# A change to a kernel

A Trainium2 kernel in Tile. Each change is traced through the code before it is run; then its result is given, and at the end why.

## The inputs

From the reference program:

~~~python
D_MODEL = 2048
BATCH = 1
SEQ = 256
DEPTH = 1
MEM_LEN = 256
RMS_EPS = 1e-6
A_HEADS = 12
A_HEAD_DIM = 128
A_WIDTH = A_HEADS * A_HEAD_DIM
MOBA_BLOCK = 256
MOBA_TOPK = 3
MOBA_Q_CHUNK = 32
REL_BUCKETS = 32
REL_MAX_DIST = 128
B_HEAD_DIM = 64
B_WIDTH = 1536
B_HEADS = B_WIDTH // B_HEAD_DIM
DECAY_LORA = max(32, int(round(1.8 * math.sqrt(D_MODEL) / 32)) * 32)
AAA_LORA = DECAY_LORA
LNX_EPS = 64e-5
C_HEADS = 4
C_HEAD_DIM = 256
C_WIDTH = C_HEADS * C_HEAD_DIM
N_BRANCHES = 3
IN_SPLITS = (3 * A_WIDTH, A_WIDTH, 3 * B_WIDTH, B_WIDTH, DECAY_LORA, AAA_LORA, C_WIDTH, C_WIDTH, N_BRANCHES * D_MODEL)
IN_WIDTH = sum(IN_SPLITS)
kernel_name = 'hybrid_moba_rwkv7_mem_block'
_first_inputs = setup_inputs
_narrow_inputs = setup_inputs
~~~

The reference program's inputs, by name, type and shape:

~~~text
x: float32 [1, 256, 2048]
mem: float32 [1, 256, 2048]
rel_bias: float32 [32, 12]
norm_g: float32 [1, 2048]
mem_norm_g: float32 [1, 2048]
w_in: float32 [1, 2048, 20672]
rw_mu_r: float32 [1, 1536]
rw_mu_k: float32 [1, 1536]
rw_mu_v: float32 [1, 1536]
rw_mu_w: float32 [1, 96]
rw_mu_a: float32 [1, 96]
rw_w0: float32 [1, 1536]
rw_w_decay2: float32 [1, 96, 1536]
rw_a0: float32 [1, 1536]
rw_w_aaa2: float32 [1, 96, 1536]
rw_k_k: float32 [1, 1536]
rw_k_a: float32 [1, 1536]
rw_r_k: float32 [1, 24, 64]
rw_lnx_w: float32 [1, 1536]
rw_lnx_b: float32 [1, 1536]
w_mem_kv: float32 [1, 2048, 2048]
w_proj_a: float32 [1, 1536, 2048]
w_proj_b: float32 [1, 1536, 2048]
w_proj_c: float32 [1, 1024, 2048]
w_out: float32 [1, 2048, 2048]
final_norm_g: float32 [2048]
~~~

## The kernel

This version passes the check below.

~~~python
import math
from collections import deque
from contextlib import ExitStack
import numpy as np
import concourse.bass as bass
import concourse.tile as tile
from concourse import mybir
from concourse._compat import with_exitstack
FT = mybir.dt.float32
FR = mybir.dt.float32r
AF = mybir.ActivationFunctionType
OP = mybir.AluOpType
AX = mybir.AxisListType
T = 256
D = 2048
HA = 12
BW = 1536
NG = 6
KC = 4
CW = 256
NEG = -1.0e30
DECAY = -math.exp(-0.5)
def bucket_onehot():
    dist = 255 - np.arange(256)
    nf = np.maximum(dist, 16).astype(np.float32)
    large = 16 + (np.log(nf / np.float32(16)) / np.float32(math.log(8.0)) * np.float32(16)).astype(np.int32)
    b = np.where(dist < 16, dist, np.minimum(large, 31))
    return (np.arange(32)[:, None] == b[None, :]).astype(np.float32)
@with_exitstack
def tile_hybrid(ctx: ExitStack, tc: tile.TileContext, x, mem, rel_bias, norm_g, mem_norm_g, w_in,
                mu_r, mu_k, mu_v, mu_w, mu_a, w0, w_decay2, a0, w_aaa2, k_k, k_a, r_k, lnx_w, lnx_b,
                w_mem_kv, w_proj_a, w_proj_b, w_proj_c, w_out, final_norm_g, onehot, out):
    nc = tc.nc
    pe, act, dve, pool = nc.tensor, nc.scalar, nc.vector, nc.gpsimd
    const = ctx.enter_context(tc.tile_pool(name="const", bufs=1))
    big = ctx.enter_context(tc.tile_pool(name="big", bufs=1))
    wp = ctx.enter_context(tc.tile_pool(name="wp", bufs=1))
    stat = ctx.enter_context(tc.tile_pool(name="stat", bufs=2))
    psum = ctx.enter_context(tc.tile_pool(name="psum", bufs=1, space=bass.MemoryType.PSUM))
    dram = ctx.enter_context(tc.tile_pool(name="dram", bufs=1, space=bass.MemoryType.DRAM))
    ctx.enter_context(tc.manual_schedule())
    def ps_main():
        return psum.tile([128, 512], FT, name="pm", bufs=4)
    def ps_side():
        return psum.tile([128, 512], FT, name="psd", bufs=4)
    hT = big.tile([128, 16, 2, 256], FR, name="hT")
    ya = big.tile([128, 12, 256], FT, name="ya")
    yb = big.tile([128, 12, 256], FT, name="yb")
    p0 = ExitStack()
    xp = p0.enter_context(tc.tile_pool(name="xp", bufs=1))
    x_sb = xp.tile([128, 2, D], FT, name="x_sb")
    xv = x[0].rearrange("(t p) d -> p t d", p=128)
    for h in range(2):
        for t in range(2):
            cs = slice(h * D // 2, (h + 1) * D // 2)
            (nc.scalar if t else nc.sync).dma_start(x_sb[:, t, cs], xv[:, t, cs])
    ident = const.tile([128, 128], FT, name="ident")
    pool.memset(ident, 1.0)
    pool.affine_select(ident, ident, pattern=[[1, 128]], compare_op=OP.is_equal, fill=0.0,
                       base=0, channel_multiplier=-1)
    epsc = const.tile([128, 2], FT, name="epsc")
    pool.memset(epsc[:, 0:1], 1e-6)
    pool.memset(epsc[:, 1:2], 64e-5)
    warm = const.tile([128, 1], FT, name="warm")
    def load_sqrt():
        act.activation(warm, epsc[:, 0:1], AF.Sqrt)
    load_sqrt()
    def flat(ap):
        n = 1
        for s in ap.shape:
            n *= s
        return bass.AP(tensor=ap.tensor, offset=ap.offset, ap=[[128, n // 128], [1, 128]])
    PC = {}
    def load_params(which, tag, eng):
        prow = xp.tile([128, 128], FT, name="prow" + tag)
        if tag == "2":
            pool.memset(prow, 0.0)
        r0 = 0
        for nm, ap, n in which:
            if n:
                eng.dma_start(prow[r0:r0 + n, :], flat(ap))
            else:
                eng.dma_start(prow[r0:r0 + 1, 0:96], ap)
                n = 1
            PC[nm] = (tag, r0)
            r0 += n
        return prow
    par = {}
    def turn_params(prow, tag, n=128):
        p = ps_side()
        pe.transpose(p[:, 0:n], prow[0:n], ident[0:n, 0:n])
        par[tag] = const.tile([128, n], FT, name="par" + tag)
        dve.tensor_copy(par[tag], p[:, 0:n])
    def pcol(nm, i, n=128):
        tag, c = PC[nm]
        return par[tag][0:n, c + i:c + i + 1]
    prow1 = load_params((("g", norm_g, 16),), "1", pool)
    prow2 = load_params((("mur", mu_r, 12), ("muk", mu_k, 12), ("muv", mu_v, 12), ("a0", a0, 12),
                         ("kk", k_k, 12), ("ka", k_a, 12), ("rk", r_k, 12), ("lnb", lnx_b, 12), ("w0", w0, 12), ("mg", mem_norm_g, 16),
                         ("muw", mu_w, 0), ("mua", mu_a, 0)), "2", pool)
    def rsqrt_a(ss, n, scale, eps, tag):
        s = stat.tile([128, n], FT, name="rs_s" + tag)
        act.activation(s, ss, AF.Sqrt, scale=scale, bias=epsc[:, eps:eps + 1])
        v = stat.tile([128, n], FT, name="rs_v" + tag)
        dve.tensor_scalar(v, ss, scale, (1e-6, 64e-5)[eps], op0=OP.mult, op1=OP.add)
        return v, s
    def rsqrt_b(v, s, n, tag):
        r = stat.tile([128, n], FT, name="rs_r" + tag)
        dve.reciprocal(r, s)
        dve.tensor_tensor(s, r, r, OP.mult)
        dve.scalar_tensor_tensor(s, s, -0.5, v, op0=OP.mult, op1=OP.mult)
        dve.scalar_tensor_tensor(r, s, 1.5, r, op0=OP.add, op1=OP.mult)
        return r
    def turned(src, g_nm, dst, k):
        p = ps_side()
        pv = p.rearrange("p (a t c) -> p a t c", a=2, t=2)
        for a in range(2):
            for t in range(2):
                pe.transpose(pv[:, a, t], src[:, t, (k + a) * 128:(k + a + 1) * 128], ident)
        def fin():
            for a in range(2):
                g = pcol(g_nm, k + a)
                act.activation(dst[:, k + a, 0], two(p)[:, a], AF.Copy, scale=g)
            for a in range(2):
                g = pcol(g_nm, k + a)
                dve.scalar_tensor_tensor(dst[:, k + a, 1], two(p)[:, a], g, dst[:, k + a, 0].bitcast(FT),
                                         op0=OP.mult, op1=OP.subtract)
        return fin
    def norm_T(src, g_nm, dst, scr):
        ss = stat.tile([128, 2], FT, name="nt_ss")
        sp = stat.tile([128, 2, 2], FT, name="nt_sp")
        H = D // 2
        for h in range(2):
            for t in range(2):
                q = src[:, t, h * H:(h + 1) * H]
                if t:
                    dve.scalar_tensor_tensor(scr[:, t], q, 1.0, q, op0=OP.mult, op1=OP.mult, accum_out=sp[:, t, h:h + 1])
                else:
                    act.activation(scr[:, t], q, AF.Square, accum_out=sp[:, t, h:h + 1])
            yield 1
        dve.tensor_reduce(ss, sp, AX.X, OP.add)
        v, s = rsqrt_a(ss, 2, 1.0 / D, 0, "n")
        rstd = rsqrt_b(v, s, 2, "n")
        for h in range(2):
            cs = slice(h * H, (h + 1) * H)
            act.activation(src[:, 0, cs], src[:, 0, cs], AF.Copy, scale=rstd[:, 0:1])
            dve.tensor_scalar(src[:, 1, cs], src[:, 1, cs], rstd[:, 1:2], None, op0=OP.mult)
        yield 2
        for k in range(0, 16, 2):
            turned(src, g_nm, dst, k)()
            yield 1
    def split(dst, src):
        act.activation(dst[:, :, 0], src, AF.Copy)
        dve.tensor_tensor(dst[:, :, 1], src, dst[:, :, 0].bitcast(FT), OP.subtract)
    flags = {}
    lanes = []
    clock = [0]
    def add_lane(gen, rest=0):
        lanes.append([clock[0] + rest, gen])
    def later(rest, fn, *a):
        def g():
            fn(*a)
            yield 1
        add_lane(g(), rest)
    def step_lanes():
        clock[0] += 1
        for ln in list(lanes):
            if ln[0] > clock[0]:
                continue
            try:
                d = next(ln[1])
                ln[0] = clock[0] + (d or 1)
            except StopIteration:
                lanes.remove(ln)
    def force(*keys):
        n = 0
        while not all(k in flags for k in keys):
            step_lanes()
            n += 1
            assert n < 3000, (keys, "stuck")
    def drain():
        n = 0
        while lanes:
            step_lanes()
            n += 1
            assert n < 3000, "stuck"
    def wait(*keys):
        while not all(k in flags for k in keys):
            yield 1
    class Job:
        def __init__(self, w, c0, n, kt, a, evac, mode="fm", m=128, before=None, pre=None, add=dve):
            self.w, self.c0, self.n, self.kt, self.a = w, c0, n, kt, a
            self.evac, self.mode, self.m, self.before, self.pre, self.add = evac, mode, m, before, pre, add
    RAWA, SPA = 3, 3
    seq = []
    at = {"dma": 0, "split": 0}
    raws, wts = {}, {}
    def issue_dma():
        i = at["dma"]
        j, c = seq[i]
        r = wp.tile([128, KC, CW], FT, name="raw", bufs=RAWA)
        W = j.w.shape[-1]
        nc.sync.dma_start(r[:, :, 0:j.n], bass.AP(tensor=j.w.tensor, offset=j.w.offset + c * KC * 128 * W + j.c0,
                                                  ap=[[W, 128], [128 * W, KC], [1, j.n]]))
        raws[i] = r
        at["dma"] += 1
    def issue_split(eng=dve, hold=None):
        i = at["split"]
        j, c = seq[i]
        w = wp.tile([128, KC, 2, CW], FR, name="wt", bufs=SPA + 1)
        r = raws.pop(i)
        act.activation(w[:, :, 0, 0:j.n], r[:, :, 0:j.n], AF.Copy)
        def low():
            eng.tensor_tensor(w[:, :, 1, 0:j.n], r[:, :, 0:j.n], w[:, :, 0, 0:j.n].bitcast(FT), OP.subtract)
        if hold is None:
            low()
        else:
            hold.append(low)
        wts[i] = w
        at["split"] += 1
    def prefetch(i, lim):
        while True:
            if at["dma"] < len(seq) and at["dma"] - at["split"] < RAWA:
                issue_dma()
            elif at["split"] < min(at["dma"], i + SPA + 1, lim):
                issue_split()
            else:
                break
    def products(j, ps, f, c, w):
        a = j.a() if callable(j.a) else j.a
        for k in range(KC):
            kt = c * KC + k
            first, last = kt == 0, kt == j.kt - 1
            if j.mode == "fm":
                hi, lo = (w[:, k, x, f * j.m:(f + 1) * j.m] for x in range(2))
                both, top = a[:, kt].rearrange("p x n -> p (x n)"), a[:, kt, 0]
            else:
                hi, lo = (a[:, kt, x, f * 128:(f + 1) * 128] for x in range(2))
                both, top = w[:, k].rearrange("p x n -> p (x n)"), w[:, k, 0]
            if j is seq[-1][0]:
                for n, (l, r) in enumerate(((hi, w[:, k, 0]), (hi, w[:, k, 1]), (lo, w[:, k, 0]))):
                    pe.matmul(ps[:, 0:256], l, r, start=first and n == 0, stop=last and n == 2)
                continue
            pe.matmul(ps[0:j.m], hi, both, start=first, stop=last, skip_group_check=True)
            pe.matmul(ps[0:j.m, 256:512], lo, top, start=False, stop=last, skip_group_check=True)
    def take(j, ps, f):
        if f == 0:
            j.t = wp.tile([128, 2, 256], FT, name="et")
            j.dst, j.done = j.evac(j.t)
        t = j.t[0:j.m, f]
        act.activation(t, ps[0:j.m, 256:512], AF.Copy)
        if j.mode == "out":
            dve.tensor_tensor(j.dst[f], ps[:, 0:256], j.dst[f], OP.add)
            dve.tensor_tensor(j.dst[f], j.dst[f], t, OP.add)
        elif j.add is pool:
            act.activation(j.dst[f], ps[0:j.m, 0:256], AF.Copy)
            pool.tensor_tensor(j.dst[f], j.dst[f], t, OP.add)
        else:
            dve.tensor_tensor(j.dst[f], ps[0:j.m, 0:256], t, OP.add)
        if f == 1:
            j.done()
    kept = []
    def issue_mm(i):
        j, c = seq[i]
        if c == 0:
            if j.before:
                j.before()
            j.ps = [None, None]
        if j.pre:
            j.pre(c)
        end = c == j.kt // KC - 1
        w = wts.pop(i)
        if j is seq[-1][0]:
            kept.append(w)
            if c == 0:
                j.ps[0] = ps_main()
            products(j, j.ps[0], 0, c, w)
            if end:
                out_half(0, j.ps[0])
                ps = ps_main()
                for cc, ww in enumerate(kept):
                    products(j, ps, 1, cc, ww)
                out_half(1, ps)
            return
        for f in range(2):
            if c == 0:
                j.ps[f] = ps_main()
            products(j, j.ps[f], f, c, w)
            if end:
                take(j, j.ps[f], f)
    def two(p):
        return p.rearrange("p (a t) -> p a t", a=2)
    w_in2, wm2 = w_in[0], w_mem_kv[0]
    QA, KA, VA, ZA = 0, 1536, 3072, 4608
    RB, KB, VB, ZB = 6144, 7680, 9216, 10752
    LW, QC, ZC, GT = 12288, 12480, 13504, 14528
    E = {}
    p1 = ExitStack()
    def open_p1():
        nm = [0]
        rw = p1.enter_context(tc.tile_pool(name="rw", bufs=1))
        E["rw"] = rw
        for k, sh in (("GS", [128, 8, 4, 128]), ("XF", [128, 8, 128]), ("X64", [64, 8, 64]),
                      ("S", [128, 2, 128])):
            E[k] = rw.tile(sh, FT, name=k)
        pool.memset(E["GS"][64:128, :, :, 0:64], 0.0)
        for k in ("XF", "X64", "S"):
            pool.memset(E[k], 0.0)
        for k in ("lw", "la"):
            E[k] = rw.tile([96, 256], FT, name=k + "_t")
    msk = const.tile([128, 2, 128], FT, name="msk")
    ones = const.tile([128, 1], FT, name="ones")
    fd = dram.tile([HA, 385], FT, name="fd")
    def consts_lane():
        rb = xp.tile([32, HA], FT, name="rb")
        oh = xp.tile([32, 256], FT, name="oh")
        pool.dma_start(rb, rel_bias)
        pool.dma_start(oh, onehot)
        pool.memset(msk, 1.0)
        pool.affine_select(msk[:, 0], msk[:, 0], pattern=[[1, 128]], compare_op=OP.is_gt, fill=0.0,
                           base=0, channel_multiplier=-1)
        pool.affine_select(msk[:, 1], msk[:, 1], pattern=[[1, 128]], compare_op=OP.is_ge, fill=0.0,
                           base=0, channel_multiplier=-1)
        pool.tensor_copy(msk[64:128, :, 0:64], msk[64:128, :, 64:128])
        pool.memset(ones, 1.0)
        fb = xp.tile([HA, 385], FT, name="fb")
        pool.memset(fb[:, 256:385], NEG)
        yield 1
        turn_params(prow2, "2")
        for nm in ("a0", "w0"):
            c = PC[nm][1]
            dve.tensor_scalar(par["2"][:, c:c + 12], par["2"][:, c:c + 12], 0.5, None, op0=OP.mult)
        p = ps_side()
        pe.matmul(p[0:HA, 0:256], rb, oh, start=True, stop=True)
        dve.tensor_copy(fb[:, 0:256], p[0:HA, 0:256])
        pool.dma_start(fd, fb)
        yield 1
    def shift_lerp(dst, d, mu, done, m=128):
        raw = E["rw"].tile([128, 2, 257], FT, name="lraw")
        pool.memset(raw[0:m, :, 0:1], 0.0)
        def fin():
            for i in range(2):
                dve.scalar_tensor_tensor(dst[i], d[0:m, i], mu[i], raw[0:m, i, 1:257], op0=OP.mult, op1=OP.add)
            done()
        def got():
            pool.tensor_tensor(d[0:m], raw[0:m, :, 0:256], raw[0:m, :, 1:257], OP.subtract)
            later(2, fin)
        return [raw[0:m, i, 1:257] for i in range(2)], got
    def lora_evac(d):
        p0.close()
        open_p1()
        def done():
            act.activation(E["lw"], E["lw"], AF.Tanh)
            flags["lora"] = True
        return shift_lerp([E["lw"], E["la"]], d, [pcol("muw", 0, 96), pcol("mua", 0, 96)], done, m=96)
    St = {}
    def rkv_evac(g, nm, mu):
        def f(d):
            if g:
                force(("rkv_free", g - 1))
            t = E["rw"].tile([128, 2, 256], FT, name=nm)
            St[nm, g] = t
            def done():
                flags[nm, g] = True
            return shift_lerp([t[:, 0], t[:, 1]], d, [pcol(mu, 2 * g), pcol(mu, 2 * g + 1)], done)
        return f
    def silu_evac(g, nm, free):
        def f(t):
            if g:
                force((free, g - 1))
            z = E["rw"].tile([128, 2, 256], FT, name=nm)
            St[nm, g] = z
            def fin():
                dve.tensor_tensor(z, z, t, OP.mult)
                flags[nm, g] = True
            def got():
                later(2, act.activation, t, z, AF.Sigmoid)
                later(3, fin)
            return [z[:, 0], z[:, 1]], got
        return f
    def keep_evac(nm, g):
        def f(_):
            if g:
                force(("attn", g - 1))
            t = E["rw"].tile([128, 2, 256], FT, name=nm)
            St[nm, g] = t
            return [t[:, 0], t[:, 1]], lambda: later(1, lambda: flags.update({(nm, g): True}))
        return f
    def pairs_lane(g):
        rw = E["rw"]
        c0 = g * 256
        yield from wait("lora")
        if g:
            yield from wait(("decay_free", g - 1))
        wd = rw.tile([96, 256], FT, name="wd")
        wa = rw.tile([96, 256], FT, name="wa")
        pool.dma_start(wd, w_decay2[0][:, c0:c0 + 256])
        pool.dma_start(wa, w_aaa2[0][:, c0:c0 + 256])
        yield 3
        p = ps_side()
        sg = rw.tile([128, 2, 256], FT, name="sg")
        for q in range(2):
            pe.matmul(p[:, q * 256:(q + 1) * 256], wd[:, q * 128:(q + 1) * 128], E["lw"], start=True, stop=True)
        for q in range(2):
            act.activation(sg[:, q], p[:, q * 256:(q + 1) * 256], AF.Tanh, scale=0.5, bias=pcol("w0", 2 * g + q))
        yield 1
        dve.tensor_scalar(sg, sg, 0.5, 0.5, op0=OP.mult, op1=OP.add)
        p = ps_side()
        av = rw.tile([128, 2, 256], FT, name="av")
        for q in range(2):
            pe.matmul(p[:, q * 256:(q + 1) * 256], wa[:, q * 128:(q + 1) * 128], E["la"], start=True, stop=True)
        for q in range(2):
            act.activation(av[:, q], p[:, q * 256:(q + 1) * 256], AF.Tanh, scale=0.5,
                           bias=pcol("a0", 2 * g + q))
        ep = rw.tile([128, 2, 2, 129], FT, name="ep")
        en = rw.tile([128, 2, 2, 129], FT, name="en")
        pool.memset(ep[:, :, :, 0:1], 0.0)
        for q in range(2):
            for c in range(2):
                for t in (0, 64):
                    dve.tensor_tensor_scan(ep[:, q, c, 1 + t:65 + t], ones.to_broadcast([128, 64]),
                                           sg[:, q, c * 128 + t:c * 128 + t + 64], 0.0, OP.mult, OP.add)
        yield 2
        mid = rw.tile([128, 2, 2, 1], FT, name="mid")
        dve.tensor_copy(mid, ep[:, :, :, 64:65])
        dve.tensor_scalar(av, av, 0.5, 0.5, op0=OP.mult, op1=OP.add)
        dve.tensor_tensor(ep[:, :, :, 0:65], ep[:, :, :, 0:65], mid.to_broadcast([128, 2, 2, 65]), OP.subtract)
        act.activation(en, ep, AF.Exp, scale=-DECAY)
        act.activation(ep, ep, AF.Exp, scale=DECAY)
        yield 1
        yield from wait(("R", g), ("K", g))
        r, k = St.pop(("R", g)), St.pop(("K", g))
        kk = rw.tile([128, 2, 256], FT, name="kk")
        km = rw.tile([128, 2, 256], FT, name="km")
        for q in range(2):
            pr = 2 * g + q
            dve.tensor_scalar(kk[:, q], k[:, q], pcol("kk", pr), None, op0=OP.mult)
            dve.tensor_scalar(km[:, q], av[:, q], -1.0, pcol("ka", pr), op0=OP.add, op1=OP.mult)
        dve.scalar_tensor_tensor(km, km, 1.0, k, op0=OP.add, op1=OP.mult)
        sq = rw.tile([128, 2, 256], FT, name="sg")
        act.activation(sq, kk, AF.Square)
        AR = rw.tile([128, 2, 2, 2, 128], FT, name="AR", bufs=2)
        tok = rw.tile([128, 2, 4, 128], FT, name="tok", bufs=2)
        nb = rw.tile([128, 2, 2, 2], FT, name="nb", bufs=2)
        bs = rw.tile([128, 2, 2, 2], FT, name="bs", bufs=2)
        esc = rw.tile([128, 2], FT, name="esc", bufs=2)
        def c2(t):
            return t.rearrange("p q (c j) -> p q c j", c=2)
        dve.tensor_tensor(AR[:, :, :, 1], c2(r), ep[:, :, :, 1:129], OP.mult)
        yield 1
        for q in range(2):
            dve.scalar_tensor_tensor(r[:, q], r[:, q], pcol("rk", 2 * g + q), km[:, q], op0=OP.mult, op1=OP.mult)
        dve.tensor_tensor(AR[:, :, :, 0], c2(kk), ep[:, :, :, 0:128], OP.mult)
        dve.tensor_tensor(av, kk, av, OP.mult)
        if g:
            yield from wait(("gram", g - 1))
        yield 1
        BK = rw.tile([128, 2, 2, 320], FT, name="BK")
        dve.tensor_tensor(BK[:, :, :, 0:128], c2(av), en[:, :, :, 1:129], OP.mult)
        dve.tensor_tensor(BK[:, :, :, 192:320], c2(km), en[:, :, :, 1:129], OP.mult)
        act.activation(BK[:, :, :, 128:192], BK[:, :, :, 0:64], AF.Copy)
        dve.tensor_tensor(esc, ep[:, :, 0, 128], en[:, :, 1, 0], OP.mult)
        flags["decay_free", g] = True
        for t, o in ((sq, nb), (r, bs)):
            p = ps_side()
            pv = p.rearrange("p (c q t) -> p c q t", c=2, q=2)
            for c in range(2):
                for q in range(2):
                    pe.transpose(pv[:, c, q], t[:, q, c * 128:(c + 1) * 128], ident)
            dve.tensor_reduce(o.rearrange("p c q h -> p (c q h)"), p.rearrange("p (u v) -> p u v", u=8), AX.X, OP.add)
        dve.tensor_scalar(nb, nb, 1e-24, -1.0, op0=OP.max, op1=OP.mult)
        dve.reciprocal(nb, nb)
        yield 1
        yield from wait(("V", g))
        yield 1
        v = St.pop(("V", g))
        for q in range(2):
            p = ps_side()
            pv = p.rearrange("p (a c) -> p a c", a=4)
            for c in range(2):
                pe.transpose(pv[:, c], v[:, q, c * 128:(c + 1) * 128], ident)
            pe.transpose(pv[:, 2], BK[:, q, 0, 192:320], ident)
            pe.transpose(pv[:, 3], BK[:, q, 0, 0:128], ident)
            act.activation(tok[:, q, 0:3], pv[:, 0:3], AF.Copy)
            for h in range(2):
                dve.tensor_scalar(tok[:, q, 3, 64 * h:64 * h + 64], pv[:, 3, 64 * h:64 * h + 64],
                                  nb[:, 0, q, h:h + 1], None, op0=OP.mult)
        flags["rkv_free", g] = True
        add_lane(rw_lane(g, AR, BK, tok, nb, bs, esc))
        yield 1
    def rw_lane(g, AR, BK, tok, nb, bs, esc):
        LO, HI = slice(0, 64), slice(64, 128)
        rw, GS, XF, X64 = (E[k] for k in ("rw", "GS", "XF", "X64"))
        if g:
            yield from wait(("state_free", g - 1))
        for c in range(2):
            for q in range(2):
                pv = [ps_side()[:, 0:384].rearrange("p (w x t) -> p w x t", w=3, x=2) for h in range(2)]
                for w, k0, cc in ((0, 0, HI), (1, 192, HI), (2, 128, LO)):
                    for h in range(2):
                        rows = slice(64 * h, 64 * h + 64)
                        pe.matmul(pv[h][:, w], BK[rows, q, c, k0:k0 + 128], AR[rows, q, c, :, cc], start=True, stop=True)
                for h in range(2):
                    u = c * 4 + q * 2 + h
                    n = nb[:, c, q, h:h + 1]
                    dve.scalar_tensor_tensor(GS[:, u, 0:2, HI], pv[h][:, 0], n, msk[:, :, HI], op0=OP.mult, op1=OP.mult)
                    dve.tensor_tensor(GS[:, u, 2:4, HI], pv[h][:, 1], msk[:, :, HI], OP.mult)
                    dve.scalar_tensor_tensor(GS[LO, u, 0:2, LO], pv[h][LO, 2], n[LO], msk[LO, :, LO],
                                             op0=OP.mult, op1=OP.mult)
                    dve.tensor_tensor(GS[HI, u, 2:4, LO], pv[h][HI, 2], msk[HI, :, LO], OP.mult)
                yield 1
        flags["gram", g] = True
        S = E["S"]
        halves = [slice(64 * h, 64 * h + 64) for h in range(2)]
        def from_v(c, AY):
            p = ps_side()
            pv = p.rearrange("p (q n) -> p q n", q=2)
            for q in range(2):
                if c:
                    pe.matmul(pv[:, q], S[:, q], AR[:, q, 1].rearrange("p x t -> p (x t)"), start=True, stop=False,
                              skip_group_check=True)
                for h, rows in enumerate(halves):
                    pe.matmul(pv[rows, q], tok[:, q, c, rows],
                              GS[:, c * 4 + 2 * q + h, 2:4].rearrange("p x t -> p (x t)"), start=(c == 0), stop=True,
                              skip_group_check=True)
            act.activation(AY, p.rearrange("p (q x t) -> p q x t", q=2, x=2), AF.Copy)
        def turn_a(AY, W):
            p = ps_side()
            for q in range(2):
                pe.transpose(p[:, q * 128:q * 128 + 128], AY[:, q, 0], ident)
            act.activation(W[:, 0], p[:, 0:256].rearrange("p (i v) -> p i v", i=4), AF.Copy)
        d1 = dram.tile([4, 8, 32, 32], FT, name="d1", bufs=2)
        d2 = dram.tile([32, 8, 4, 32], FT, name="d2", bufs=2)
        D4 = [slice(32 * d, 32 * d + 32) for d in range(4)]
        for d, s in enumerate(D4):
            nc.sync.dma_start(d1[d].rearrange("u s t -> s u t"), GS[s, :, 0, s])
        NB = rw.tile([128, 32, 32], FT, name="NB")
        X = rw.tile([128, 8, 32], FT, name="X")
        tmp = rw.tile([128, 2, 64], FT, name="fs_t")
        pool.memset(X, 0.0)
        for r in range(4):
            pool.memset(X[D4[r]].rearrange("p k c -> p (k c)")[:, r:256:36], 1.0)
        yield 1
        for s in D4:
            nc.sync.dma_start(NB[s], d1.rearrange("d u s t -> (d u) s t"))
        for w in range(2, 4):
            nc.sync.dma_start(GS[LO, :, w, LO], GS[HI, :, w, LO])
        yield 2
        for c in range(31, 0, -1):
            k0 = max(0, (c - 3 + 3) // 4)
            m = 8 - k0
            half = (c // 2, c) if c > 3 else (0, c)
            parts = [half] + ([(0, c // 2)] if c > 3 else [])
            tv = []
            for lo, hi in parts:
                t = tmp[:, len(tv):len(tv) + 1, 0:m * (hi - lo)].rearrange("p o (k n) -> p (o k) n", k=m)
                tv.append(t)
                dve.tensor_tensor(t, X[:, k0:8, c:c + 1].to_broadcast([128, m, hi - lo]),
                                  NB[:, lo:hi, c].rearrange("p (o n) -> p o n", o=1).to_broadcast([128, m, hi - lo]),
                                  OP.mult)
            for t, (lo, hi) in zip(tv, parts):
                dve.tensor_tensor(X[:, k0:8, lo:hi], X[:, k0:8, lo:hi], t, OP.add)
            if c % 5 == 0:
                yield 1
            if c == 25:
                pool.memset(GS[HI, :, 2:4, LO], 0.0)
            if c == 15:
                if g:
                    yield from wait(("pair_free", g - 1))
                AY0 = rw.tile([128, 2, 2, 128], FT, name="AY0", tag="Yq")
                from_v(0, AY0)
            if c == 10:
                W = rw.tile([128, 2, 4, 64], FT, name="W")
                turn_a(AY0, W)
        for r, s in enumerate(D4):
            nc.sync.dma_start(d2[:, :, r], X[s])
        yield 1
        XN = rw.tile([128, 8, 32], FT, name="XN")
        XT = rw.tile([128, 8, 32], FT, name="XT")
        for d, s in enumerate(D4):
            nc.sync.dma_start(XN[s], d2[8 * d:8 * d + 8].rearrange("u k r c -> (k r) u c"))
        yield 3
        dve.transpose(XT, XN)
        yield 1
        for s in D4:
            pool.tensor_copy(XF[s, :, s], XT[s])
        Z = rw.tile([128, 8, 32], FT, name="Z")
        p = ps_side()
        pv = p[:, 0:256].rearrange("p (u s) -> p u s", u=8)
        for b in (0, 64):
            lo, hi = slice(b, b + 32), slice(b + 32, b + 64)
            for u in range(8):
                pe.matmul(pv[hi, u], GS[lo, u, 0, hi], XN[lo, u], start=True, stop=True,
                          tile_position=(b, b + 32))
        for hi in (slice(32, 64), slice(96, 128)):
            act.activation(Z[hi], pv[hi], AF.Copy)
        for s in D4[0:2]:
            act.activation(X64[s, :, s], XN[s], AF.Copy)
        yield 1
        p = ps_side()
        pv = p[:, 0:256].rearrange("p (u s) -> p u s", u=8)
        for b in (0, 64):
            lo, hi = slice(b, b + 32), slice(b + 32, b + 64)
            for u in range(8):
                pe.matmul(pv[lo, u], Z[hi, u], XT[hi, u], start=True, stop=True, tile_position=(b + 32, b))
        for u in range(8):
            pe.matmul(pv[32:64, u], XT[32:64, u], Z[32:64, u], start=True, stop=True, tile_position=(32, 32))
        act.activation(X64[32:64, :, 0:32], pv[32:64], AF.Copy)
        for b in (0, 64):
            act.activation(XF[b:b + 32, :, b + 32:b + 64], pv[b:b + 32], AF.Copy)
        yield 1
        Z2 = rw.tile([128, 8, 64], FT, name="Z2", tag="NB")
        p = ps_side()
        pv = p.rearrange("p (u s) -> p u s", u=8)
        for u in range(8):
            pe.matmul(pv[64:128, u], GS[0:64, u, 0, 64:128], X64[:, u], start=True, stop=True)
        act.activation(Z2[64:128, 0:4], pv[64:128, 0:4], AF.Copy)
        dve.tensor_copy(Z2[64:128, 4:8], pv[64:128, 4:8])
        yield 1
        p = ps_side()
        pv = p.rearrange("p (u s) -> p u s", u=8)
        for u in range(8):
            pe.matmul(pv[0:64, u], Z2[64:128, u], XF[64:128, u, 64:128], start=True, stop=True)
        act.activation(XF[0:64, :, 64:128], pv[0:64], AF.Copy)
        yield 1
        Tt = rw.tile([128, 2, 2, 2, 128], FT, name="Tt", tag="NB")
        AY1, YT = Tt[:, 0], Tt[:, 1]
        for c in range(2):
            AY = (AY0, AY1)[c]
            if c:
                from_v(1, AY)
                yield 1
                W = rw.tile([128, 2, 4, 64], FT, name="W")
                turn_a(AY, W)
                yield 1
            p = ps_side()
            pv = p[:, 0:256].rearrange("p (i v) -> p i v", i=4)
            for i in range(4):
                pe.matmul(pv[:, i], XF[:, c * 4 + i], W[:, 0, i], start=True, stop=True)
            act.activation(W[:, 1], pv, AF.Copy)
            yield 1
            if c == 0:
                p = ps_side()
                pv = p[:, 0:128].rearrange("p (q v) -> p q v", q=2)
                for q in range(2):
                    for h, rows in enumerate(halves):
                        pe.matmul(pv[rows, q], tok[:, q, 2, rows], tok[:, q, 0, rows], start=True, stop=False)
                        pe.matmul(pv[rows, q], tok[:, q, 3, rows], W[:, 1, q * 2 + h], start=False, stop=True)
                for rows in halves:
                    dve.tensor_tensor(S[rows, :, rows], pv[rows],
                                      esc[rows].rearrange("p (q o) -> p q o", o=1).to_broadcast([64, 2, 64]), OP.mult)
            p = ps_side()
            pv = p[:, 0:256].rearrange("p (q t) -> p q t", q=2)
            for q in range(2):
                for h, rows in enumerate(halves):
                    pe.matmul(pv[rows, q], W[:, 1, 2 * q + h], GS[:, c * 4 + 2 * q + h, 1], start=True, stop=True)
            dve.tensor_tensor(YT[:, c], pv, AY[:, :, 1], OP.add)
            yield 1
        flags["state_free", g] = True
        lnw = rw.tile([128, 1, 256], FT, name="lnw")
        pool.dma_start(lnw[:, 0], bass.AP(tensor=lnx_w.tensor, offset=lnx_w.offset + g * 256, ap=[[0, 128], [1, 256]]))
        yield 1
        Y = rw.tile([128, 8, 64], FT, name="Y")
        p = ps_side()
        for c in range(2):
            for q in range(2):
                pe.transpose(p[:, c * 256 + q * 128:c * 256 + q * 128 + 128], YT[:, c, q], ident)
        py = p.rearrange("p (u v) -> p u v", u=8)
        mean = rw.tile([128, 8], FT, name="gn_m")
        dve.tensor_reduce(mean, py, AX.X, OP.add)
        dve.tensor_scalar(mean, mean, 1.0 / 64, None, op0=OP.mult)
        def b64(t):
            return t.rearrange("p (u o) -> p u o", o=1).to_broadcast([128, 8, 64])
        dve.tensor_tensor(Y, py, b64(mean), OP.subtract)
        yield 1
        Yq = rw.tile([128, 8, 64], FT, name="Yq")
        act.activation(Yq, Y, AF.Square)
        yield 1
        var = rw.tile([128, 8], FT, name="gn_v")
        dve.tensor_reduce(var, Yq, AX.X, OP.add)
        sv, ssq = rsqrt_a(var, 8, 1.0 / 64, 1, "g")
        yield 1
        rstd = rsqrt_b(sv, ssq, 8, "g")
        dve.tensor_tensor(Y, Y, b64(rstd), OP.mult)
        Yc = Y.rearrange("p (c x) v -> p c (x v)", c=2)
        pool.tensor_tensor(Yc, Yc, lnw.to_broadcast([128, 2, 256]), OP.mult)
        for c in range(2):
            dve.tensor_tensor(
                Yq[:, c * 4:c * 4 + 4].rearrange("p (q h) v -> p q h v", q=2),
                tok[:, :, c].rearrange("p q (h v) -> p q h v", h=2),
                bs[:, c].rearrange("p q (h o) -> p q h o", o=1).to_broadcast([128, 2, 2, 64]), OP.mult)
        yield 2
        dve.tensor_tensor(Y, Y, Yq, OP.add)
        flags["pair_free", g] = True
        yield 2
        yield from wait(("zsb", g))
        p = ps_side()
        pv = p.rearrange("p (q c t) -> p q c t", q=2, c=2)
        for q in range(2):
            for c in range(2):
                pe.transpose(pv[:, q, c], Y[:, c * 4 + 2 * q:c * 4 + 2 * q + 2].rearrange("p h v -> p (h v)"), ident)
        z = St.pop(("zsb", g))
        for q in range(2):
            dve.scalar_tensor_tensor(yb[:, 2 * g + q], two(p)[:, q], pcol("lnb", 2 * g + q), z[:, q],
                                     op0=OP.add, op1=OP.mult)
        flags["rw", g] = True
        yield 1
    def attn_a(g):
        rw = E["rw"]
        fr = dram.tile([2, 128, 385], FT, name="fr", bufs=2)
        pool.dma_start(fr, bass.AP(tensor=fd.tensor, offset=fd.offset + 2 * g * 385, ap=[[385, 2], [0, 128], [1, 385]]))
        bias = rw.tile([128, 2, 256], FT, name="bias")
        pool.dma_start(bias, bass.AP(tensor=fr.tensor, offset=fr.offset + 127,
                                     ap=[[384, 128], [128 * 385, 2], [1, 256]]))
        yield from wait(("qa", g), ("ka", g))
        q, k = St[("qa", g)], St[("ka", g)]
        p1_, p0_ = ps_side(), ps_side()
        for h in range(2):
            pe.matmul(p1_[:, h * 256:h * 256 + 256], q[:, h, 128:256], k[:, h], start=True, stop=True)
        for h in range(2):
            pe.matmul(p0_[:, h * 128:h * 128 + 128], q[:, h, 0:128], k[:, h, 0:128], start=True, stop=True)
        s = rw.tile([128, 2, 384], FT, name="as")
        sc = 128.0 ** -0.5
        dve.scalar_tensor_tensor(s[:, :, 0:256], two(p1_), sc, bias, op0=OP.mult, op1=OP.add)
        dve.scalar_tensor_tensor(s[:, :, 256:384], two(p0_[:, 0:256]), sc, bias[:, :, 128:256], op0=OP.mult, op1=OP.add)
        mx = rw.tile([128, 2, 2], FT, name="amx", bufs=2)
        sm = rw.tile([128, 2, 2], FT, name="asm", bufs=2)
        parts = ((0, slice(0, 256)), (1, slice(256, 384)))
        for i, sl in parts:
            dve.tensor_reduce(mx[:, i], s[:, :, sl], AX.X, OP.max, negate=True)
        yield 1
        for h in range(2):
            for i, sl in parts:
                act.activation(s[:, h, sl], s[:, h, sl], AF.Exp, bias=mx[:, i, h:h + 1], accum_out=sm[:, i, h:h + 1])
        yield 1
        dve.reciprocal(sm, sm)
        for h in range(2):
            for i, sl in parts:
                dve.tensor_scalar(s[:, h, sl], s[:, h, sl], sm[:, i, h:h + 1], None, op0=OP.mult)
        yield 3
        pT = rw.tile([128, 2, 384], FT, name="pT")
        for h in range(2):
            p = ps_side()
            for i, o in ((0, 256), (1, 0), (2, 128)):
                pe.transpose(p[:, i * 128:i * 128 + 128], s[:, h, o:o + 128], ident)
            act.activation(pT[:, h], p[:, 0:384], AF.Copy)
        yield 1
        yield from wait(("va", g))
        v = St[("va", g)]
        p = ps_side()
        for h in range(2):
            pe.matmul(p[:, h * 256:h * 256 + 256], v[:, 0, h * 128:h * 128 + 128], pT[:, h, 0:256],
                      start=True, stop=False, skip_group_check=True)
            pe.matmul(p[:, h * 256 + 128:h * 256 + 256], v[:, 1, h * 128:h * 128 + 128], pT[:, h, 256:384],
                      start=False, stop=True, skip_group_check=True)
        yield from wait(("zsa", g))
        dve.tensor_tensor(ya[:, 2 * g:2 * g + 2], two(p), St[("zsa", g)], OP.mult)
        flags["attn", g] = True
        yield 1
    norm_r = []
    fins = {}
    consts = []
    held = []
    def x_stats():
        scr = xp.tile([128, 2, D // 2], FT, name="nt_scr")
        sp = stat.tile([128, 2, 3], FT, name="x_sp")
        dve.memset(sp, 0.0)
        def sq(eng, t, c0, n, i):
            q, o, acc = x_sb[:, t, c0:c0 + n], scr[:, int(eng is dve), 0:n], sp[:, t, i:i + 1]
            if eng is dve:
                dve.scalar_tensor_tensor(o, q, 1.0, q, op0=OP.mult, op1=OP.mult, accum_out=acc)
            else:
                act.activation(o, q, AF.Square, accum_out=acc)
        sq(act, 0, 0, 1024, 0)
        sq(dve, 1, 0, 1024, 0)
        sq(act, 0, 1024, 1024, 1)
        turn_params(prow1, "1", 16)
        p = ps_side()
        pe.transpose(p[:, 0:128], x_sb[:, 0, 1024:1152], ident)
        for i in range(18):
            pe.transpose(p[:, 0:128], ident, ident)
        sq(dve, 1, 1024, 512, 1)
        sq(act, 1, 1536, 512, 2)
        ss = stat.tile([128, 2], FT, name="x_ss")
        dve.tensor_reduce(ss, sp, AX.X, OP.add)
        v, s = rsqrt_a(ss, 2, 1.0 / D, 0, "n")
        issue_split(hold=held)
        norm_r.append(rsqrt_b(v, s, 2, "n"))
    def x_quarter(q):
        r, cs = norm_r[0], slice(512 * q, 512 * q + 512)
        act.activation(x_sb[:, 0, cs], x_sb[:, 0, cs], AF.Copy, scale=r[:, 0:1])
        dve.tensor_scalar(x_sb[:, 1, cs], x_sb[:, 1, cs], r[:, 1:2], None, op0=OP.mult)
        fins[q] = [turned(x_sb, "g", hT, 4 * q + 2 * a) for a in range(2)]
    def lora_pre(c):
        if c == 0:
            x_stats()
            x_quarter(0)
            x_quarter(1)
            held.pop()()
        elif c < 3:
            x_quarter(c + 1)
        for f in fins.pop(c):
            f()
        if c == 0:
            issue_split(pool)
            consts.append(consts_lane())
            next(consts[0])
        if c == 3:
            next(consts[0])
            prefetch(3, 6)
    jobs = [Job(w_in2, LW, 192, 16, hT, lora_evac, m=96, pre=lora_pre, add=pool)]
    RJ, AJ = [], []
    for g in range(NG):
        c = g * 256
        RJ += [Job(w_in2, RB + c, 256, 16, hT, rkv_evac(g, "R", "mur"), add=pool, before=(lambda g=g: add_lane(pairs_lane(g)))),
               Job(w_in2, KB + c, 256, 16, hT, rkv_evac(g, "K", "muk"), add=pool),
               Job(w_in2, VB + c, 256, 16, hT, rkv_evac(g, "V", "muv"), add=pool),
               Job(w_in2, ZB + c, 256, 16, hT, silu_evac(g, "zsb", "rw"), add=pool)]
        AJ += [Job(w_in2, QA + c, 256, 16, hT, keep_evac("qa", g), add=pool),
               Job(w_in2, KA + c, 256, 16, hT, keep_evac("ka", g), add=pool, before=(lambda g=g: add_lane(attn_a(g)))),
               Job(w_in2, ZA + c, 256, 16, hT, silu_evac(g, "zsa", "attn"), add=pool),
               Job(w_in2, VA + c, 256, 16, hT, keep_evac("va", g), mode="tm", add=pool)]
    for g in range(NG):
        r, a = RJ[4 * g:4 * g + 4], AJ[3 * g:3 * g + 3]
        jobs += [r[0], r[1], r[2], a[0], a[1], a[2], r[3]]
    jobs += AJ[3 * NG:-2] + [AJ[-1], AJ[-2]]
    p2 = ExitStack()
    def open_p2():
        drain()
        p1.close()
        late = ctx.enter_context(tc.tile_pool(name="late", bufs=1))
        E["ycs"] = late.tile([128, 8, 2, 256], FR, name="ycs")
        cw = p2.enter_context(tc.tile_pool(name="cw", bufs=1))
        E["cw"] = cw
        E["mT"] = cw.tile([128, 16, 2, 256], FR, name="mT")
        E["zc"] = cw.tile([128, 8, 256], FT, name="zc")
        pm = ExitStack()
        mw = pm.enter_context(tc.tile_pool(name="mw", bufs=1))
        m_sb = mw.tile([128, 2, D], FT, name="m_sb")
        scr = mw.tile([128, 2, D // 2], FT, name="m_scr")
        nc.sync.dma_start(m_sb, mem[0].rearrange("(t p) d -> p t d", p=128))
        def mem_lane():
            yield 5
            yield from norm_T(m_sb, "mg", E["mT"], scr)
            flags["mT"] = True
            pm.close()
            E["aw"] = p2.enter_context(tc.tile_pool(name="aw", bufs=1))
        add_lane(mem_lane())
    def c_evac(nm, i, where):
        def f(t):
            def high():
                St[nm, i] = x = E[where].tile([128, 2, 2, 256], FR, name=nm, bufs=2)
                act.activation(x[:, :, 0], t, AF.Copy)
            def low():
                x = St[nm, i]
                dve.tensor_tensor(x[:, :, 1], t, x[:, :, 0].bitcast(FT), OP.subtract)
                flags[nm, i] = True
            def got():
                later(2, high)
                later(3, low)
            return [t[:, 0], t[:, 1]], got
        return f
    def zc_evac(i):
        def f(t):
            z = E["zc"][:, 2 * i:2 * i + 2]
            def fin():
                dve.tensor_tensor(z, z, t, OP.mult)
                flags["zc", i] = True
            def got():
                later(2, act.activation, t, z, AF.Sigmoid)
                later(3, fin)
            return [z[:, 0], z[:, 1]], got
        return f
    def three(o, l, r, first, last):
        for n, (x, y) in enumerate(((0, 0), (0, 1), (1, 0))):
            pe.matmul(o, l(x), r(y), start=first and n == 0, stop=last and n == 2)
    def attn_c(h):
        zc = E["zc"]
        yield from wait(("qc", h), ("kmm", h))
        q, km = St["qc", h], St["kmm", h]
        cw = E["aw"]
        p = ps_side()
        pv = p.rearrange("p (t m) -> p t m", t=2)
        for t in range(2):
            for d in range(2):
                three(pv[:, t], lambda x: q[:, d, x, t * 128:t * 128 + 128], lambda x: km[:, d, x], d == 0, d == 1)
        mx = cw.tile([128, 4], FT, name="cmx", bufs=2)
        s = cw.tile([128, 2, 256], FT, name="cs", bufs=2)
        dve.tensor_reduce(mx[:, 0:2], pv, AX.X, OP.max)
        dve.tensor_scalar(mx[:, 0:2], mx[:, 0:2], -1.0 / 16, None, op0=OP.mult)
        yield 1
        for t in range(2):
            act.activation(s[:, t], pv[:, t], AF.Exp, bias=mx[:, t:t + 1], scale=1.0 / 16,
                           accum_out=mx[:, 2 + t:3 + t])
        yield 1
        dve.reciprocal(mx[:, 2:4], mx[:, 2:4])
        for t in range(2):
            dve.tensor_scalar(s[:, t], s[:, t], mx[:, 2 + t:3 + t], None, op0=OP.mult)
        yield 1
        p = ps_side()
        pv = p.rearrange("p (k t q) -> p k t q", k=2, t=2)
        for k in range(2):
            for t in range(2):
                pe.transpose(pv[:, k, t], s[:, t, k * 128:k * 128 + 128], ident)
        pT = cw.tile([128, 2, 2, 256], FR, name="cpT", bufs=2)
        act.activation(pT[:, :, 0], two(p), AF.Copy)
        dve.tensor_tensor(pT[:, :, 1], two(p), pT[:, :, 0].bitcast(FT), OP.subtract)
        yield 1
        yield from wait(("vmm", h))
        vm = St["vmm", h]
        p = ps_side()
        pv = p.rearrange("p (d q) -> p d q", d=2)
        for d in range(2):
            for k in range(2):
                three(pv[:, d], lambda x: vm[:, k, x, d * 128:d * 128 + 128], lambda x: pT[:, k, x], k == 0, k == 1)
        yt = cw.tile([128, 2, 256], FT, name="yt", bufs=2)
        act.activation(yt, pv, AF.Copy)
        yield from wait(("zc", h))
        yield 1
        dve.tensor_tensor(yt, yt, zc[:, 2 * h:2 * h + 2], OP.mult)
        yield 1
        split(E["ycs"][:, 2 * h:2 * h + 2], yt)
        yield 1
    def start_c():
        force("mT")
        for h in range(4):
            add_lane(attn_c(h))
    qj = [Job(w_in2, QC + 256 * i, 256, 16, hT, c_evac("qc", i, "cw")) for i in range(4)]
    kj = [Job(wm2, 256 * i, 256, 16, lambda: E["mT"], c_evac("kmm", i, "aw")) for i in range(4)]
    vj = [Job(wm2, 1024 + 256 * i, 256, 16, lambda: E["mT"], c_evac("vmm", i, "aw"), mode="tm") for i in range(4)]
    zj = [Job(w_in2, ZC + 256 * i, 256, 16, hT, zc_evac(i)) for i in range(4)]
    zj[0].before, kj[0].before = open_p2, start_c
    jobs += zj[0:3] + [qj[0], kj[0], vj[0], qj[1], kj[1], vj[1], qj[2], kj[2], vj[2], qj[3], kj[3], vj[3], zj[3]]
    s3 = ExitStack()
    def open_p3():
        drain()
        p2.close()
        late2 = ctx.enter_context(tc.tile_pool(name="late2", bufs=1))
        E["late2"] = late2
        E["mg"] = late2.tile([128, 16, 2, 256], FR, name="mg")
        p3 = s3.enter_context(tc.tile_pool(name="p3", bufs=1))
        for nm, n in (("a", 12), ("b", 12)):
            E["y" + nm + "s"] = p3.tile([128, n, 2, 256], FR, name="y" + nm + "s")
        def split_lane():
            for nm, y in (("a", ya), ("b", yb)):
                for i in range(0, 12, 2):
                    split(E["y" + nm + "s"][:, i:i + 2], y[:, i:i + 2])
                    yield 1
                flags["y" + nm + "s"] = True
        add_lane(split_lane())
    gates = {}
    def gate_evac(nm):
        def f(_):
            t = E["late2"].tile([128, 2, 256], FT, name="gt" + nm)
            gates[nm] = t
            return [t[:, 0], t[:, 1]], lambda: later(2, act.activation, t, t, AF.Sigmoid)
        return f
    def proj_evac(nm, c):
        def f(t):
            g = gates[nm]
            def got():
                dve.tensor_tensor(g, t, g, OP.mult)
                if nm == "b":
                    pool.tensor_tensor(g, g, gates["a"], OP.add)
                if nm == "c":
                    m = E["mg"][:, 2 * c:2 * c + 2]
                    gb = gates["b"]
                    later(1, lambda: dve.tensor_tensor(g, g, gb, OP.add))
                    later(2, lambda: act.activation(m[:, :, 0], g, AF.Copy))
                    later(3, lambda: dve.tensor_tensor(m[:, :, 1], g, m[:, :, 0].bitcast(FT), OP.subtract))
            return [t[:, 0], t[:, 1]], got
        return f
    wps = {"a": (w_proj_a[0], 12), "b": (w_proj_b[0], 12), "c": (w_proj_c[0], 8)}
    for c in range(8):
        for i, nm in enumerate("abc"):
            jobs.append(Job(w_in2, GT + i * D + c * 256, 256, 16, hT, gate_evac(nm),
                            before=(open_p3 if c == 0 and i == 0 else None)))
        for nm in "abc":
            w, kt = wps[nm]
            jobs.append(Job(w, c * 256, 256, kt, lambda nm=nm: E["y" + nm + "s"], proj_evac(nm, c),
                            before=((lambda nm=nm: force("y" + nm + "s")) if c == 0 and nm != "c" else None)))
    def open_p4():
        s3.close()
        p4 = ctx.enter_context(tc.tile_pool(name="p4", bufs=1))
        E["p4"] = p4
        load_sqrt()
        E["xo"] = p4.tile([128, 2, D], FT, name="xo")
        E["xg"] = p4.tile([128, 2, D], FT, name="xg")
        E["sso"] = p4.tile([128, 2, 8], FT, name="sso")
        E["gfin"] = p4.tile([128, 1, D], FT, name="gfin")
        nc.sync.dma_start(E["xo"], xv)
        nc.scalar.dma_start(E["gfin"], bass.AP(tensor=final_norm_g.tensor, offset=final_norm_g.offset,
                                               ap=[[0, 128], [1, D]]))
    def by_g(c):
        cs = slice(c * 256, c * 256 + 256)
        pool.tensor_tensor(E["xg"][:, :, cs], E["xo"][:, :, cs],
                           E["gfin"][:, :, cs].to_broadcast([128, 2, 256]), OP.mult)
    def out_evac(c):
        def f(t):
            cs = slice(c * 256, c * 256 + 256)
            xo = E["xo"]
            def squares():
                for f in range(2):
                    act.activation(t[:, f], xo[:, f, cs], AF.Square, accum_out=E["sso"][:, f, c:c + 1])
            def got():
                by_g(c)
                later(2, squares)
            return [xo[:, f, cs] for f in range(2)], got
        return f
    def out_half(t, ps):
        xo, xg = E["xo"], E["xg"]
        cs = slice(1792, 2048)
        s = E["p4"].tile([128, 256], FT, name="osq", bufs=2)
        dve.tensor_tensor(xo[:, t, cs], ps[:, 0:256], xo[:, t, cs], OP.add)
        act.activation(s, xo[:, t, cs], AF.Square, accum_out=E["sso"][:, t, 7:8])
        ss = stat.tile([128, 1], FT, name="o_ss")
        dve.tensor_tensor(xg[:, t, cs], xo[:, t, cs], E["gfin"][:, 0, cs], OP.mult)
        dve.tensor_reduce(ss, E["sso"][:, t], AX.X, OP.add)
        v, s = rsqrt_a(ss, 1, 1.0 / D, 0, "o")
        rstd = rsqrt_b(v, s, 1, "o")
        ov = out[0].rearrange("(t p) d -> p t d", p=128)
        for c0, n, eng in ((0, 512, dve), (512, 512, act), (1024, 512, dve), (1536, 512, dve)):
            cs = slice(c0, c0 + n)
            if eng is act:
                act.activation(xo[:, t, cs], xg[:, t, cs], AF.Copy, scale=rstd)
            else:
                eng.tensor_scalar(xo[:, t, cs], xg[:, t, cs], rstd, None, op0=OP.mult)
            (nc.sync if eng is dve else nc.scalar).dma_start(ov[:, t, cs], xo[:, t, cs])
    wo = w_out[0]
    jobs += [Job(wo, c * 256, 256, 16, lambda: E["mg"], out_evac(c), mode="out", before=(open_p4 if c == 0 else None))
             for c in range(8)]
    for j in jobs:
        for c in range(j.kt // KC):
            seq.append((j, c))
    for _ in range(RAWA):
        issue_dma()
    for i in range(len(seq)):
        if i:
            prefetch(i, i + 1 if i < 4 else len(seq))
        issue_mm(i)
        step_lanes()
_INS = ['x', 'mem', 'rel_bias', 'norm_g', 'mem_norm_g', 'w_in', 'rw_mu_r', 'rw_mu_k', 'rw_mu_v', 'rw_mu_w',
        'rw_mu_a', 'rw_w0', 'rw_w_decay2', 'rw_a0', 'rw_w_aaa2', 'rw_k_k', 'rw_k_a', 'rw_r_k', 'rw_lnx_w',
        'rw_lnx_b', 'w_mem_kv', 'w_proj_a', 'w_proj_b', 'w_proj_c', 'w_out', 'final_norm_g']
_OUTS = [((1, 256, 2048), 'float32')]
def kernel(**inputs):
    import numpy as _np
    import concourse.bacc as _bacc
    import concourse.tile as _tile
    from concourse import mybir as _mybir
    from concourse.bass_utils import run_bass_kernel_spmd as _run
    nc = _bacc.Bacc("TRN2", target_bir_lowering=False, num_devices=1)
    arrays, args = {}, []
    for name in _INS + ['onehot']:
        a = bucket_onehot() if name == 'onehot' else _np.ascontiguousarray(inputs[name])
        arrays[f"in_{name}_dram"] = a
        args.append(nc.dram_tensor(f"in_{name}_dram", a.shape, _mybir.dt.from_np(a.dtype), kind="ExternalInput").ap())
    for i, (shape, dtype) in enumerate(_OUTS):
        dt = _mybir.dt.from_np(_np.dtype(dtype))
        args.append(nc.dram_tensor(f"out_{i}_dram", shape, dt, kind="ExternalOutput").ap())
    with _tile.TileContext(nc) as tc:
        tile_hybrid(tc, *args)
    r = _run(nc, [arrays], core_ids=[0])
    got = tuple(r.results[0][f"out_{i}_dram"] for i in range(len(_OUTS)))
    return got[0]
~~~

## The check

Each version is built for the chip and then run in the instruction-level simulator with its race detector on. The run must end, and the outputs must be finite and agree with the reference within bounds. A version can fail by a data race, a semaphore race, a deadlock, NaN or inf, wrong values, a read of memory that it has not written, or a refusal by the build. The simulator fills memory that was never written with NaN and refuses most reads of bytes that still belong to an earlier tile. Tile gives a tile its slot at its first write; tiles of one tag take their slots in the order in which the code first writes them, while other ready work may be reordered; a deadlock over slots is found when the kernel is built.

## Change 1, to the kernel above

~~~diff
--- before.py
+++ after.py
@@ -311,6 +311,7 @@
     msk = const.tile([128, 2, 128], FT, name="msk")
     ones = const.tile([128, 1], FT, name="ones")
     fd = dram.tile([HA, 385], FT, name="fd")
+    fr = dram.tile([HA, 128, 385], FT, name="fr")
     def consts_lane():
         rb = xp.tile([32, HA], FT, name="rb")
         oh = xp.tile([32, 256], FT, name="oh")
@@ -333,8 +334,11 @@
         p = ps_side()
         pe.matmul(p[0:HA, 0:256], rb, oh, start=True, stop=True)
         dve.tensor_copy(fb[:, 0:256], p[0:HA, 0:256])
-        pool.dma_start(fd, fb)
-        yield 1
+        nc.scalar.dma_start(fd, fb)
+        yield 1
+        for h in range(0, HA, 4):
+            pool.dma_start(fr[h:h + 4], bass.AP(tensor=fd.tensor, offset=fd.offset + h * 385,
+                                                ap=[[385, 4], [0, 128], [1, 385]]))
     def shift_lerp(dst, d, mu, done, m=128):
         raw = E["rw"].tile([128, 2, 257], FT, name="lraw")
         pool.memset(raw[0:m, :, 0:1], 0.0)
@@ -707,10 +711,8 @@
         yield 1
     def attn_a(g):
         rw = E["rw"]
-        fr = dram.tile([2, 128, 385], FT, name="fr", bufs=2)
-        pool.dma_start(fr, bass.AP(tensor=fd.tensor, offset=fd.offset + 2 * g * 385, ap=[[385, 2], [0, 128], [1, 385]]))
         bias = rw.tile([128, 2, 256], FT, name="bias")
-        pool.dma_start(bias, bass.AP(tensor=fr.tensor, offset=fr.offset + 127,
+        pool.dma_start(bias, bass.AP(tensor=fr.tensor, offset=fr.offset + 2 * g * 128 * 385 + 127,
                                      ap=[[384, 128], [128 * 385, 2], [1, 256]]))
         yield from wait(("qa", g), ("ka", g))
         q, k = St[("qa", g)], St[("ka", g)]
~~~

### Trace

1. Hunks, in order.
 - Hunk 1 adds one DRAM tile `fr` of `[HA, 128, 385]` fp32 beside `fd`, in pool `dram` with bufs=1.
 - Hunk 2 moves the store `fb` to `fd` from the GpSimd queue to the ScalarE queue. It keeps `yield 1` after it and puts a three-trip loop of GpSimd DMAs, `fd` to `fr[h:h + 4]`, behind that yield.
 - Hunk 3 removes the per-g `fr` tile (`bufs=2`) and its fill from `attn_a`. The `bias` load now reads the shared `fr` at offset `2 * g * 128 * 385 + 127`.

2. Shapes and indices of the new fill. For h = 0, 4, 8 the destination is `fr[h:h + 4]`, shape [4, 128, 385]. The source is `[[385, 4], [0, 128], [1, 385]]` from `h * 385`, also 4 x 128 x 385. The three trips cover heads 0-11, and the last source element is 11*385 + 384 = 4619, inside 12*385 = 4620. The zero step is on the source, where a DMA may repeat elements, and the destination names each element once. As written text, the loop would fill all of `fr`.

3. Indices of the new read. `bias` reads offset 2g*49280 + 127 with `[[384, 128], [128 * 385, 2], [1, 256]]`. Its last element within one head is 127 + 127*384 + 255 = 49150, under 128*385 = 49280. For g = 0 the heads are 0 and 1; for g = 2, 4 and 5; for g = 5, 10 and 11. The largest offset is 11*49280 + 49150, inside 12*49280. Row p, column j maps to 127 + 384p + j = 385p + (127 - p + j), the same skew as before. Bounds hold.

4. The moved store. `nc.scalar.dma_start(fd, fb)` copies fp32 to fp32 from SBUF to DRAM, with no cast or accumulate, so the ScalarE queue may carry it. Its inputs are `fb[:, 256:385]`, written by the GpSimd memset, and `fb[:, 0:256]`, written by the VectorE copy. Tile derives both waits from tile accesses. `fb` lives in `xp`, which closes in `lora_evac`; the store is traced before that, in the `c == 3` call of `lora_pre`. This place is sound.

5. Who executes the loop behind the yield? `consts_lane` is a generator, so its body runs only as far as callers advance it. The callers are in `lora_pre`: at `c == 0`, `consts.append(consts_lane())` and `next(consts[0])`; at `c == 3`, `next(consts[0])`. It is not passed to `add_lane`, so `step_lanes`, `force` and `drain` never touch it.

6. Hand run of the generator.
 - First `next` (c == 0): loads `rb` and `oh`, builds `msk` and `ones`, sets `fb[:, 256:385]`, and stops at the first `yield 1`.
 - Between (c == 1, 2): no `next`.
 - Second `next` (c == 3): `turn_params(prow2, "2")`, halving of `a0` and `w0`, the matmul into `p`, the copy to `fb`, the store to `fd`, and a stop at the second `yield 1`.
 - Third `next`: needed to reach `for h in range(0, HA, 4)`.
 The LORA job has kt=16 and KC=4, so c takes only 0, 1, 2, 3, and only that job has `pre=lora_pre`. `consts` is used on no other line.

7. Could anything else resume it? When a suspended generator is discarded it is closed at its yield, which does not run the statements after it. In the old code nothing followed the second yield, so two advances sufficed. Now the three DMAs are never traced, and no instruction writing `fr` enters the program.

8. Other writers of `fr`: `attn_a` was the former writer, and its `pool.dma_start(fr, ...)` is deleted. No remaining line has `fr` as a destination. `fd` is written and then read by nobody.

9. First reader. `attn_a(0)` is added by the `before` of the first `KA` job. On its first step it issues the GpSimd DMA from `fr` at offset 127 into `bias`. Those bytes were never written under that name. The read has no producer for Tile to order it after, and the tile has had no first write. Whether the builder refuses such a read or the simulator meets the NaN fill, the cause is a read of unwritten memory. If execution continued, `dve.scalar_tensor_tensor(s[:, :, 0:256], two(p1_), sc, bias, ...)` would carry NaN into the softmax and `ya`.

10. Remaining places. `bias` is a single slot reused across g, with its readers tracked as before. Dropping the double-buffered `fr` removes no semaphore written by hand. SBUF and PSUM allocations are unchanged; `fr` is 12*128*385*4 = 2,365,440 bytes of DRAM, small against 24 GiB. No race arises on `fr`, since it has no writer.

11. Weighing: the unexecuted fill is certain on every schedule, while the queue move and the indices are clean. NaN in the outputs would be only a consequence. The forecast is a failure by a read of never-written memory, first met at the `bias` load for g = 0.

Verdict before the run: it reads memory that it has not written, or goes out of bounds (chance of passing: 3 in 100).

### Result

The version produced NaN or inf.

~~~text
NonfiniteError: fr_112 has 65536 nan elements, 100%
~~~

## Trying a fix

Steps 5 to 9 already found it: the fill of `fr` lies behind a `yield 1` that nobody passes. The message's 65536 elements are the 128 x 2 x 256 of the `bias` read, and 100% NaN fits an untouched `fr_112`. The repair tried here is to advance `consts_lane` once more before `attn_a(0)`.

~~~diff
--- before.py
+++ after.py
@@ -811,4 +811,5 @@
             next(consts[0])
             prefetch(3, 6)
+            add_lane(consts.pop())
     jobs = [Job(w_in2, LW, 192, 16, hT, lora_evac, m=96, pre=lora_pre, add=pool)]
     RJ, AJ = [], []
~~~

The `step_lanes` call after the last LORA `issue_mm` resumes the generator, traces all three fills, and drops it on StopIteration, long before the first `KA` job adds `attn_a(0)`. The fills use only DRAM tiles, so the closed `xp` does not matter. Tile then sees writer before reader on `fd` and `fr`. The remaining risk is in the wider four-head DMAs or their tracking, which had never run; each keeps the old access form, so that risk is small. Chance of passing: 93 in 100.

The patched version passed the check.

The pass confirms that the one added line lets the fill run and that the `bias` loads then read written rows; the patched version was not run on a chip. It cures the fault and gives up no part of the change: the shared `fr`, the ScalarE store and the four-head loop all stay. Putting the loop above the second `yield 1` is another place to mend. The queue move was not tested alone.

## Why change 1 failed

The deciding rule comes from the code: statements behind a yield run only when some caller advances the generator again. Before the change nothing followed the second yield, and `attn_a` filled its own `fr` just before its `bias` load, so two advances were enough. A chip would be harmed too (not run): no instruction puts the relative bias into those DRAM bytes, so the attention scores would be formed from whatever they held.

The trace in hindsight. The forecast was right, and by the right cause. Steps 5 to 8 decided it, and they hold: two advances of `consts_lane`, a third needed, and the other writer deleted. The counts hold on recount: 4619 as last source element, 49150 under 49280, and 2,365,440 bytes.

Step 9 left open whether the build would refuse the read. The result settles that: the run reported the NaN at `fr` itself, not at an output. Step 9 did not form the size of the first `bias` load, which would have predicted the count. The pass of the patched version bears out the bounds of steps 2 and 3 as far as the check can see.

To carry over. When work is added after a yield in a generator that is advanced by hand, count the `next` calls against the yields and check whether a scheduler also holds it, above all when the same change deletes the buffer's former writer.
